# A change to a kernel

A Trainium2 kernel in raw Bass. Each change is traced through the code before it is run; then its result is given, and at the end why.

## The inputs

From the reference program:

~~~python
D_MODEL = 1024
BATCH = 1
SEQ = 256
DEPTH = 2
HGRN_HEADS = 4
HGRN_DIM = 128
HGRN_WIDTH = HGRN_HEADS * HGRN_DIM
RET_HEADS = 4
RET_DIM = 128
RET_WIDTH = RET_HEADS * RET_DIM
SWA_Q_HEADS = 8
SWA_KV_HEADS = 2
SWA_DIM = 64
SWA_Q_WIDTH = SWA_Q_HEADS * SWA_DIM
SWA_KV_WIDTH = SWA_KV_HEADS * SWA_DIM
WINDOW = 128
SWA_BLOCK = 128
N_BRANCHES = 3
CHUNK = 64
ROPE_THETA = 10000.0
N_MEM = 256
X_HEADS = 4
X_DIM = D_MODEL // X_HEADS
PEER_HEADS = 8
PEER_N_KEYS = 128
PEER_N_EXPERTS = PEER_N_KEYS * PEER_N_KEYS
PEER_TOPK = 16
PEER_QDIM = 256
PEER_HALF = PEER_QDIM // 2
PEER_TOK_BLOCK = 128
EPS = 1e-6
NEG_BIG = -1e30
TINY = 1e-30
IN_SIZES = (HGRN_WIDTH,) * 4 + (RET_WIDTH,) * 4 + (SWA_Q_WIDTH, SWA_KV_WIDTH, SWA_KV_WIDTH, N_BRANCHES * D_MODEL)
IN_COLS = int(sum(IN_SIZES))
IN_SPLITS = tuple(int(c) for c in np.cumsum(IN_SIZES)[:-1])
kernel_name = 'hybrid_hgrn2_retnet_swa_peer'
_drawn_inputs = setup_inputs
def setup_inputs(seed: int = 0) -> dict:
    key = jax.random.key(seed)
    ks = jax.random.split(key, 24)
    f32 = jnp.float32
    nrm = lambda k, shape, scale: jax.random.normal(k, shape, f32) * scale
    gain = lambda k, shape: 1.0 + 0.02 * jax.random.normal(k, shape, f32)
    offset = jax.random.randint(ks[2], (BATCH, 1), 0, 4096, dtype=jnp.int32)
    positions = offset + jnp.arange(SEQ, dtype=jnp.int32)[None, :]
    return {
        'x': nrm(ks[0], (BATCH, SEQ, D_MODEL), 1.0),
        'mem': nrm(ks[1], (BATCH, N_MEM, D_MODEL), 1.0),
        'positions': positions,
        'ln_mix': gain(ks[3], (DEPTH, D_MODEL)),
        'w_in': nrm(ks[4], (DEPTH, D_MODEL, IN_COLS), D_MODEL ** -0.5),
        'lb_param': nrm(ks[5], (DEPTH, HGRN_WIDTH), 1.0),
        'hgrn_norm': gain(ks[6], (DEPTH, HGRN_WIDTH)),
        'swa_sinks': nrm(ks[7], (DEPTH, SWA_Q_HEADS), 0.5),
        'w_br_hgrn': nrm(ks[8], (DEPTH, HGRN_WIDTH, D_MODEL), HGRN_WIDTH ** -0.5),
        'w_br_ret': nrm(ks[9], (DEPTH, RET_WIDTH, D_MODEL), RET_WIDTH ** -0.5),
        'w_br_swa': nrm(ks[10], (DEPTH, SWA_Q_WIDTH, D_MODEL), SWA_Q_WIDTH ** -0.5),
        'w_out': nrm(ks[11], (DEPTH, D_MODEL, D_MODEL), D_MODEL ** -0.5),
        'ln_xq': gain(ks[12], (DEPTH, D_MODEL)),
        'ln_xkv': gain(ks[13], (DEPTH, D_MODEL)),
        'w_xq': nrm(ks[14], (DEPTH, D_MODEL, D_MODEL), D_MODEL ** -0.5),
        'w_xk': nrm(ks[15], (DEPTH, D_MODEL, D_MODEL), D_MODEL ** -0.5),
        'w_xv': nrm(ks[16], (DEPTH, D_MODEL, D_MODEL), D_MODEL ** -0.5),
        'w_xo': nrm(ks[17], (DEPTH, D_MODEL, D_MODEL), D_MODEL ** -0.5),
        'ln_ffn': gain(ks[18], (DEPTH, D_MODEL)),
        'peer_wq': nrm(ks[19], (DEPTH, D_MODEL, PEER_HEADS * PEER_QDIM), D_MODEL ** -0.5),
        'peer_keys': nrm(ks[20], (DEPTH, 2, PEER_HEADS, PEER_N_KEYS, PEER_HALF), PEER_HALF ** -0.5),
        'peer_u': nrm(ks[21], (DEPTH, PEER_N_EXPERTS, D_MODEL), D_MODEL ** -0.5),
        'peer_v': nrm(ks[22], (DEPTH, PEER_N_EXPERTS, D_MODEL), PEER_HEADS ** -0.5),
        'ln_final': gain(ks[23], (D_MODEL,)),
    }
def setup_inputs(seed=0):
    import zlib
    import numpy as np
    out = dict(_drawn_inputs(seed))
    spreads = {}
    factors = {'swa_sinks': 4.165, 'ln_xq': 3.651, 'ln_xkv': 3.042, 'ln_final': 2.904}
    for name, (base, spread) in spreads.items():
        noise = np.random.default_rng([zlib.crc32(name.encode()), seed]).standard_normal(out[name].shape)
        drawn = base * np.exp(spread * noise) if base else spread * noise
        out[name] = jnp.asarray(drawn.astype(out[name].dtype))
    for name, factor in factors.items():
        out[name] = (out[name] * factor).astype(out[name].dtype)
    return out
~~~

## The kernel

This version passes the check below. Parts that the changes do not touch are left out, as marked.

~~~python
from contextlib import ExitStack
import numpy as np
import concourse.bass as bass
from concourse import mybir
ALU = mybir.AluOpType
ACT = mybir.ActivationFunctionType
AX = mybir.AxisListType
F32 = mybir.dt.float32
F32R = mybir.dt.float32r
BF16 = mybir.dt.bfloat16
I32 = mybir.dt.int32
U32 = mybir.dt.uint32
P = 128
D = 1024
KC = D // P
T = 256
# ... lines 17 to 21 left out
HEADS = 4
SWA_DIM = 64
N_MEM = 256
XH = 4
PH = 8
TOPK = 16
NK = 128
SLOTS = 4
AHEAD = 96
BATCH = 4
CHUNK = 16
CHUNKS = T // CHUNK
BATCHES = T // BATCH
GB = 8
PURE = 8
HEAD = 4
CANDS = HEAD * TOPK + (TOPK - HEAD) * HEAD
MIXED = 2
ALONE = PURE * SLOTS + 2
WOVEN = 28
TURN = 2 * AHEAD - NK
G_RQ, G_RK, G_RV, G_RG, G_SQ, G_SKV, G_HF, G_HQ, G_HI, G_HG = range(10)
G_GATE = 10
G_BR0, G_LATE, G_BR1, G_BR2 = 15, 16, 17, 18
G_BR = (G_BR0, G_BR1, G_BR2)
G_OUT, G_XK, G_XQ, G_XV, G_XO = 19, 21, 23, 25, 27
G_WQ = 29
G_AHEAD = 33
G_MAIN = G_AHEAD + AHEAD // SLOTS
N_MAIN = (NK - AHEAD) // 2
G_TAIL = G_MAIN + N_MAIN
N_TAIL = AHEAD // SLOTS
GROUPS = G_TAIL + N_TAIL
T_RQ, T_RV, T_RG, T_SQ, T_SKV, T_HF, T_HQ, T_HI, T_HG, T_GATE = 0, 8, 10, 14, 18, 20, 24, 28, 30, 34
T_LATE = 58
T_BR = (54, 62, 66)
T_OUT, T_XK, T_XQ, T_XV, T_XO, T_WQ, TILES = 70, 78, 86, 94, 98, 106, 122
P_RV, P_HI, P_XV, PAIRS = 0, 1, 2, 4
SQUARES = KC + KC + KC // 2
GATES_OF = (0, KC, 2 * KC)
LEVELS = (0, 1, 2, 4, 8, 16, 32, 64, 128)
def lay_constants():
    f = np.float32
    lin = np.arange(64, dtype=f) * (f(1) / f(63))
# ... lines 66 to 79 stand in the diff
    decay = np.zeros((P, HEADS, 3 * P))
    for h in range(HEADS):
        decay[:, h, 0:P] = np.where(t >= s, np.exp(gamma[h] * (t - s)), 0)
        decay[:, h, P:2 * P] = np.exp(gamma[h] * (t + P - s))
        decay[:, h, 2 * P:] = decay[:, h, 0:P]
    decay *= P ** -0.5
    level = np.zeros((P, 7, P), np.int32)
    for i, m in enumerate(LEVELS[1:8]):
        level[:, i] = (s // (2 * m) == t // (2 * m)) & ((s // m) % 2 == 0) & ((t // m) % 2 == 1)
    window = np.zeros((P, 3 * P), f)
    window[:, 0:P] = np.where(t <= s, 0, NEG_BIG)
# ... lines 91 to 97 stand in the diff
    ctx = ExitStack()
    with ctx:
        def sb(name, shape, dt=F32):
            return ctx.enter_context(nc.sbuf_tensor(name, shape, dt))
        sems = {}
        def sem(name):
            if name not in sems:
                sems[name] = ctx.enter_context(nc.semaphore(name))
            return sems[name]
        x = sb("x", [P, KC, T])
        ring = sb("ring", [P, SLOTS, D])
        w_hi = sb("w_hi", [P, SLOTS, D], F32R)
        w_lo = sb("w_lo", [P, SLOTS, D], F32R)
        h_r = sb("h_r", [P, 2, KC, T], F32R)
        with nc.sbuf_tensor("o_r", [P, 6144], F32R) as o_r:
            pass
        o_f = sb("o_f", [P, 6144])
        freq = sb("freq", [P, 2])
        ident = sb("ident", [P, P])
        iota = sb("iota", [P, P], BF16)
        iota_f = sb("iota_f", [P, P])
        ones = sb("ones", [P, P])
        zeros = sb("zeros", [P, P], BF16)
        smalls = sb("smalls", [P, DEPTH, 44])
        small = sb("small", [P, 44])
        gains = {"mix": 0, "xq": 8, "xkv": 16, "ffn": 24}
        hgain = small[:, 32:36]
        sink = small[:, 36:44]
        lower_all = sb("lower_all", [P, DEPTH, HEADS])
        low = sb("low", [P, HEADS])
        oml = sb("oml", [P, HEADS])
        eps_pair = sb("eps", [P, 2])
        eps, spare = eps_pair[:, 0:1], eps_pair[:, 1:2]
        rinv = sb("rinv", [P, T])
        minv = sb("minv", [P, N_MEM])
        negm = sb("negm", [P, 8])
        mx = sb("mx", [P, 8])
        rsum = sb("rsum", [P, 8])
        esink = sb("esink", [P, 8])
        with nc.sbuf_tensor("arena_r", [P, 27392], F32R) as arena_r:
            pass
        arena = sb("arena", [P, 27392])
        def part(at, *shape, dt=F32, of=arena):
            n = int(np.prod(shape)) // (2 if dt is BF16 else 1)
            v = of[:, at:at + n]
            if of is arena and dt is not F32:
                v = v.bitcast(dt)
            if len(shape) == 1:
                return v
            names = "abcd"[:len(shape)]
            return v.rearrange(f"p ({' '.join(names)}) -> p {' '.join(names)}",
                               **{k: n for k, n in zip(names, shape)})
        rq = part(0, HEADS, T)
        rk = part(1024, HEADS, T)
        rtmp = part(2048, HEADS, T)
        st = part(3072, HEADS, 3 * P)
        rv = part(4608, NT, 512)
        rg = part(5632, HEADS, T)
        rgs = part(6656, HEADS, T)
        hf = part(7680, HEADS, T)
        hq = part(8704, HEADS, T)
        hi = part(9728, NT, 512)
        hg = part(10752, HEADS, T)
        wqk = part(11776, 5, T)
        wv = part(14336, NT, P)
        gates = part(14592, 24, T)
        sv_cols = part(20480, T)
        decay = part(20736, HEADS, 3 * P)
        level_mask = part(22272, 7, P, dt=I32)
        window = part(23168, 3 * P)
        cosb = part(23552, 2, T)
        sinb = part(24064, 2, T)
# ... lines 170 to 176 stand in the diff
        cum = part(4608, 4 * T)
        kin = part(5632, 4 * T)
        hgs = rgs
        qin = part(13056, 4 * T)
        left = part(0, 4 * T)
        right = part(1024, 4 * T)
        span = part(2048, 4 * T)
        small_f = part(8704, 4 * T)
        hgo = part(2048, HEADS, T)
        square = part(14592, KC, T)
        h = part(16640, KC, T)
        xq = part(0, KC, T)
        xp = part(2048, 8, N_MEM)
        xpt = part(4096, XH, 2, T)
        mem = part(24832, KC, N_MEM)
        kT = part(11776, KC, N_MEM)
        xv = part(18688, NT, D)
        keys = part(20736, 2 * PH, NK)
        actv = part(0, AHEAD, T)
        kscore = part(10240, 2, NT, SLOTS, NK)
        pq = part(14336, 2 * SLOTS, T)
        cand = part(16640, PH, CANDS)
        candw = part(17536, PH, CANDS)
        hot = part(18688, P, TOPK)
        place = part(20736, 3, P)
        cidx = part(21760, PH, TOPK, dt=U32)
        cij = part(21888, 2, P, dt=U32)
        cbest = part(22272, NT, PH, TOPK)
        gsum = part(22528, NT, PH)
        work = part(22784, NT, SLOTS, NK)
        best = part(23808, NT, PH, 2, TOPK)
        idx = part(24320, NT, PH, 2, TOPK, dt=U32)
        sel = part(22784, NT, 3, P)
        col2 = part(26624, T)
        w_head_r = part(26880, T, of=arena_r)
        one1 = part(5120, 2, BATCH, P, of=o_r)
        one2 = part(24576, 2, BATCH, 2, P, of=arena_r)
        stage = part(1024, 2, NK, CHUNK, of=o_f)
        gate_tiles = part(1024, 2, CHUNKS, GB, CHUNK, of=o_f)
        y_rows = part(0, NT, D)
# ... lines 217 to 228 left out
        bank = ctx.enter_context(nc.psum_tensor("banks", [P, 8, 512], F32))
# ... lines 230 to 245 left out
        def pview(b, banks, pattern, **k):
            return bank[:, b:b + banks, :].rearrange("p b n -> p (b n)").rearrange(pattern, **k)
# ... lines 248 to 253 left out
        def table_out(parity):
            return pview(6 - 4 * parity, 2, "p (t u b) -> p t u b", t=BATCH, u=2)
# ... lines 256 to 258 left out
        def bc(ap, axis, n):
            s = list(ap.shape)
            s.insert(axis, n)
            return ap.unsqueeze(axis).to_broadcast(s)
# ... lines 263 to 268 left out
        def _(sp):
# ... lines 270 to 278 left out
            for dst, src in ((freq[:, :], a["c_freq"]), (ident[:, :], a["c_ident"]), (iota_f[:, :], a["c_iota"])):
                sp.dma_start(dst, src).then_inc(sem("consts"), 16)
# ... lines 281 to 285 left out
            for l in range(DEPTH):
# ... lines 287 to 322 left out
                if l + 1 == DEPTH:
                    sp.dma_start(gfin, a["gfin"].partition_broadcast(P).rearrange("p a d -> p (a d)")
# ... lines 325 to 346 left out
        def _(pe):
            pe.wait_ge(sem("setup_dve"), 1)
            for n in range(24):
                pe.matmul(bank[:, 1, :], zeros[:, :], bc(zeros[:, :], 1, 4), start=True, stop=True)
# ... lines 351 to 353 left out
            def rms_sums(src, chunks, ready, at, out):
                pe.wait_ge(ready, at)
                for k in range(chunks):
                    m = pe.matmul(out, ones[:, :], src[:, k, :], start=(k == 0), stop=(k == chunks - 1))
# ... lines 358 to 373 left out
            for l in range(DEPTH):
                def ev(name, n=1, per=1):
                    pe.wait_ge(sem(name), l * per + n)
# ... lines 377 to 382 left out
                def all_free(n):
                    pe.wait_ge(sem("bank_free"), l * TILES + n + 2)
# ... lines 385 to 390 left out
                def feature_tile(g, s, n, src, norm=None, pairs=None, parts=None):
                    wait_tile(g, s)
                    bank_free(n)
                    for k in range(KC):
# ... lines 395 to 397 left out
                            ev(parts, k + 1, KC)
                        if pairs and k % 2 == 0:
                            ev(pairs, k // 2 + 1, KC // 2)
                        m = product3(tile_out(s), weights(s, k), [v[:, k, :] for v in src], k == 0, k == KC - 1)
                    m.then_inc(sem(f"slot{s}_used"), 1)
                def wide_tile(g, s, n, src, pairs=None):
                    wait_tile(g, s)
                    bank_free(n)
                    for k in range(KC):
                        if pairs and k % 2 == 0:
                            ev(pairs, k // 2 + 1, KC // 2)
                        hi, lo = weights(s, k)
                        pe.matmul(wide_out(s), hi, src[:, :, k, :], start=(k == 0), stop=False)
                        m = pe.matmul(tile_out(s), lo, src[:, 0, k, :], start=False, stop=(k == KC - 1))
                    m.then_inc(sem(f"slot{s}_used"), 1)
                def token_group(g, n, src):
                    for s in range(SLOTS):
                        wait_tile(g, s)
                        for t in range(NT):
                            if s == 0:
                                bank_free(n + t)
                            for c in range(2):
                                k = 2 * s + c
                                m = product3(bank[:, 4 + t, :], [v[:, k, t * P:(t + 1) * P] for v in src],
                                             [w[:, s, c * 512:(c + 1) * 512] for w in (w_hi, w_lo)], k == 0, k == KC - 1)
                            if t:
                                m.then_inc(sem(f"slot{s}_used"), 1)
                            elif s == SLOTS - 1:
                                m.then_inc(sem("token_half"), 1)
                def group(g, n, tile, src):
                    for s in range(SLOTS):
                        tile(g, s, n + s, src)
                def groups(g0, count, n0, tile, src):
                    settle()
                    with pe.Fori(0, count) as i:
                        group(g0 + i, n0 + i * SLOTS, tile, src)
                settle()
                for t in range(2 * SLOTS):
                    feature_tile(G_RQ + t // SLOTS, t % SLOTS, T_RQ + t, u_r, parts=None if t else "u_ready")
                    if t == 0:
# ... lines 438 to 450 stand in the diff
                for hd in range(HEADS):
                    pe.matmul(bank[:, hd, 0:2 * P], rk[:, hd, 0:P], rq[:, hd, :], start=True, stop=True)
                    m = pe.matmul(bank[:, hd, 2 * P:3 * P], rk[:, hd, P:T], rq[:, hd, P:T], start=True, stop=True)
                m.then_inc(sem("ret_scored"), 1)
                group(G_SQ, T_SQ, feature_tile, hr)
                for s in range(2):
                    feature_tile(G_SKV, s, T_SKV + s, hr)
                for s in range(2, SLOTS):
                    wait_tile(G_SKV, s)
                    pe.sem_inc(sem(f"slot{s}_used"), 1)
                def weighted(values, out0):
                    for hd in range(HEADS):
                        o = pview(out0, 2, "p (h t) -> p h t", h=HEADS)[:, hd, :]
                        v = values[:, :, hd * P:(hd + 1) * P]
                        pe.matmul(o[:, 0:P], v[:, 0, :], st[:, hd, 0:P], start=True, stop=True)
                        pe.matmul(o[:, P:T], v[:, 0, :], st[:, hd, P:2 * P], start=True, stop=False)
                        m = pe.matmul(o[:, P:T], v[:, 1, :], st[:, hd, 2 * P:3 * P], start=False, stop=True)
                    return m
# ... lines 469 to 478 stand in the diff
                group(G_HF, T_HF, feature_tile, hr)
                ev("win_roped")
                ev("ret_squared")
                for j in range(2):
                    m = pe.matmul(bank[:, j, :], ones[:, :], rtmp[:, 2 * j:2 * j + 2, :], start=True, stop=True)
                m.then_inc(sem("ret_normsum"), 1)
                group(G_HQ, T_HQ, feature_tile, hr)
                def window_scores(half):
                    p0 = half * SWA_DIM
                    for j in range(4):
                        q = wqk[p0:p0 + SWA_DIM, j, :]
                        k = wqk[p0:p0 + SWA_DIM, 4, :]
                        pe.matmul(bank[:, j, 0:P], q[:, 0:P], k[:, 0:P], start=True, stop=True)
                        m = pe.matmul(bank[:, j, P:3 * P], q[:, P:T], k, start=True, stop=True)
                    m.then_inc(sem("win_scored"), 1)
                def window_turn(half):
                    ev("win_probs", half + 1, 2)
                    for j in range(4):
                        for n in range(3):
                            m = pe.transpose(bank[:, j, n * P:(n + 1) * P], wp[:, j, n * P:(n + 1) * P], ident[:, :])
                    m.then_inc(sem("win_turned"), 1)
                def window_values(half):
                    ev("win_turned_out", half + 1, 2)
                    p0 = half * SWA_DIM
                    o = pview(6, 2, "p (h t) -> p h t", h=4)
                    for j in range(4):
                        v = wv[:, :, p0:p0 + SWA_DIM]
                        pe.matmul(o[p0:p0 + SWA_DIM, j, 0:P], v[:, 0, :], wpt[:, j, 0:P], start=True, stop=True)
                        pe.matmul(o[p0:p0 + SWA_DIM, j, P:T], v[:, 0, :], wpt[:, j, P:2 * P], start=True, stop=False)
                        m = pe.matmul(o[p0:p0 + SWA_DIM, j, P:T], v[:, 1, :], wpt[:, j, 2 * P:3 * P],
                                      start=False, stop=True)
                    m.then_inc(sem("win_summed"), 1)
                ev("ret_rooted")
                ev("sv_out")
                window_scores(0)
                token_group(G_HI, T_HI, hr)
                ev("ret_out")
                if l == 0:
                    rms_sums(square, KC, sem("mem_squared"), 1, bank[:, 6, 0:T]).then_inc(sem("mem_summed"), 1)
                feature_tile(G_HG, 0, T_HG, hr)
# ... lines 519 to 532 left out
                def level(i, left=left, right=right):
                    ev("level_ready", i + 1, 9)
                    for j in range(HEADS * NT):
                        m = pe.matmul(pview(0, 2, "p (j t) -> p j t", j=8)[:, j, :], left[:, j * P:(j + 1) * P],
# ... lines 537 to 544 left out
                level(0, kin, qin)
                for q in range(12):
                    feature_tile(G_GATE + 2 + q // SLOTS, q % SLOTS, T_GATE + 8 + q, hr)
                    if q % 3:
                        i = q // 3 * 2 + q % 3
                        if i < 8:
                            level(i)
                        else:
                            level_across()
                def branch_group(b):
                    all_free(T_BR[b])
# ... lines 556 to 568 left out
                all_free(T_LATE)
# ... lines 570 to 587 left out
                for hd in range(XH):
                    all_free(T_XQ + 2 * hd + 2)
# ... lines 590 to 604 left out
                for k in range(KC):
                    if k in (0, 4):
                        all_free(T_XO - 2 if k == 0 else T_XO)
# ... lines 608 to 689 left out
                for b in range(4):
                    pe.matmul(bank[:, b, :], zeros[:, :], bc(zeros[:, :], 1, 4), start=True, stop=True)
# ... lines 692 to 696 left out
                def down(g, s, n, parity):
                    wait_tile(g, s)
                    pe.wait_ge(sem("gated"), l * NK + n + 1)
                    for t in range(NT):
                        for u, v in ((0, 0), (1, 0), (0, 1)):
                            for half in range(2):
                                m = pe.matmul(bank[:, 2 * t + half, :], gated_r[v][:, parity, t * P:(t + 1) * P],
                                              (w_hi, w_lo)[u][:, s, half * 512:(half + 1) * 512],
# ... lines 705 to 726 left out
        def _(act):
            def high_part(g, s):
                loaded(act, g, s)
                act.activation(w_hi[:, s, :], ring[:, s, :], ACT.Copy).then_inc(sem(f"high{s}"), 1)
            act.sem_inc(sem("bank_free"), 2)
            act.sem_inc(sem("up_free"), 2)
            act.sem_inc(sem("keys_out"), 2)
            act.sem_inc(sem("keys_read"), 2)
            act.sem_inc(sem("spread_free"), 2)
            for parity in range(2):
                act.sem_inc(sem(f"gates_kept{parity}"), 16)
            act.wait_ge(sem("lb_shifted"), 1)
            act.activation(lbp, lower_all[:, :, :], ACT.Exp).then_inc(sem("lb_exp"), 1)
            act.activation(spare[:, :], eps[:, :], ACT.Sqrt)
            def squares(b):
                act.activation(square[:, 2 * b:2 * b + 2, :], x[:, 2 * b:2 * b + 2, :], ACT.Square
                               ).then_inc(sem("squared"), 1)
            def unscaled_high(b, gain):
                for k in (2 * b, 2 * b + 1):
                    act.activation(u_r[0][:, k, :], x[:, k, :], ACT.Copy, scale=gain[:, k:k + 1]).then_inc(sem("u_high"), 1)
            high_part(0, 0)
            act.wait_ge(sem("small_loaded"), 16)
            for b in range(KC // 2):
                act.wait_ge(sem(f"x{2 * b}_loaded"), 16)
                unscaled_high(b, smalls[:, 0, 0:KC])
                if b:
                    squares(b - 1)
            high_part(0, 1)
            squares(KC // 2 - 1)
            high_part(0, 2)
            def take_root(n, b=6):
                act.wait_ge(sem("summed"), n + 1)
                act.activation(rinv[:, :], bank[:, b, 0:T], ACT.Sqrt, bias=eps[:, :], scale=1.0 / D
                               ).then_inc(sem("rooted"), 1)
            for l in range(DEPTH):
                def ev(name, n=1, per=1):
                    act.wait_ge(sem(name), l * per + n)
                def copied(n):
                    act.wait_ge(sem("bank_free"), l * TILES + n + 2)
                def split_next(g, s):
                    used(act, l * GROUPS + g, s)
                    high_part(l * GROUPS + g + 1, s)
                def parts(src, dst, made, at, per, done):
                    ev(made, at, per)
# ... lines 771 to 778 stand in the diff
                    split_next(G_RQ + t // SLOTS, t % SLOTS)
                    if t < SLOTS:
                        pair_high(0, t)
                    if t == SLOTS:
                        for dst, src in ((decay, a["c_decay"]), (level_mask, a["c_level"]), (window, a["c_window"])):
                            act.dma_start(dst, src).then_inc(sem("tables"), 16)
                        act.dma_start(mem, a["mem"]).then_inc(sem("mem_loaded"), 16)
                def evac(g, s, dst):
                    used(act, l * GROUPS + g, s)
                    act.activation(dst, tile_out(s).rearrange("p (a t) -> p a t", a=dst.shape[1]), ACT.Copy
                                   ).then_inc(sem("bank_free"), 1)
                    high_part(l * GROUPS + g + 1, s)
                def evac_low(g, s, dst):
                    used(act, l * GROUPS + g, s)
                    act.activation(dst, wide_out(s)[:, 1:2, :], ACT.Copy).then_inc(sem("low_out"), 1)
                    high_part(l * GROUPS + g + 1, s)
                def evac_group(g, out, n0=0):
                    for s in range(SLOTS):
                        evac(g, s, out(n0 + s))
                def evac_groups(g0, count, out):
                    with act.Fori(0, count) as i:
                        evac_group(g0 + i, out, i * SLOTS)
                def pass_group(g):
                    for s in range(SLOTS):
                        split_next(g, s)
                def by_feature(dst):
                    return lambda n: dst[:, bass.ds(n, 1), :]
                def token_half(t, g, n, dst):
                    if t == 0:
                        ev("token_half", n + 1, PAIRS)
                    else:
                        used(act, l * GROUPS + g, SLOTS - 1)
                    act.activation(dst(t), bank[:, 4 + t, :], ACT.Copy).then_inc(sem("bank_free"), 1)
                    if t:
                        high_part(l * GROUPS + g + 1, SLOTS - 1)
                def token_halves(g, n, dst):
                    for t in range(NT):
                        token_half(t, g, n, dst)
                ev("angles", 2, 4)
                act.activation(sinb[:, 0, :], sinb[:, 0, :], ACT.Sin).then_inc(sem("trig"), 1)
                act.activation(cosb[:, 0, :], cosb[:, 0, :], ACT.Sin).then_inc(sem("trig"), 1)
# ... lines 820 to 824 left out
                act.activation(sinb[:, 1, :], sinb[:, 1, :], ACT.Sin).then_inc(sem("trig"), 1)
                act.activation(cosb[:, 1, :], cosb[:, 1, :], ACT.Sin).then_inc(sem("trig"), 1)
                copied(T_SQ)
                act.activation(rgs, rg, ACT.Sigmoid).then_inc(sem("ret_sig"), 1)
                evac_group(G_SQ, by_feature(wqk))
                evac(G_SKV, 0, sv_cols.rearrange("p (a t) -> p a t", a=1))
                evac(G_SKV, 1, wqk[:, 4:5, :])
# ... lines 832 to 834 left out
                ro = pview(6, 2, "p (h t) -> p h t", h=HEADS)
# ... lines 836 to 840 left out
                act.activation(rrms, pview(0, 2, "p (h t) -> p h t", h=HEADS), ACT.Sqrt, bias=eps[:, :],
                               scale=1.0 / P).then_inc(sem("ret_rooted"), 1)
                evac_group(G_HQ, by_feature(hq))
                def window_exp(half, heads=range(4)):
                    ev("win_max", half + 1, 2)
                    for j in heads:
                        for t, (c0, c1) in enumerate(((0, P), (P, 3 * P))):
# ... lines 848 to 852 left out
                def window_turned(half):
                    ev("win_turned", half + 1, 2)
                    act.activation(wpt, bank[:, 0:4, 0:3 * P], ACT.Copy).then_inc(sem("win_turned_out"), 1)
                def window_out(half):
                    ev("win_summed", half + 1, 2)
                    p0 = half * SWA_DIM
                    act.activation(branch_r[0][p0:p0 + SWA_DIM, 1, :, :],
                                   pview(6, 2, "p (h t) -> p h t", h=4)[p0:p0 + SWA_DIM], ACT.Copy
# ... lines 861 to 874 left out
                for n, (dst, src, scale) in enumerate(((cum, hf, 1.0), (kin, hf, -1.0), (qin, hq, 1.0))):
                    act.activation(dst, src.rearrange("p h t -> p (h t)"), ACT.Sigmoid, scale=scale
# ... lines 877 to 1098 left out
                def y_out(t, half):
                    act.activation(y_rows[:, t, half * 512:(half + 1) * 512], bank[:, 2 * t + half, :], ACT.Copy
                                   ).then_inc(sem(f"y_out{t}{half}"), 1)
# ... lines 1102 to 1129 left out
        def _(dve):
            chained = [0]
            def link(ins):
                chained[0] += 1
                ins.then_inc(sem("setup_chain"), 1)
                dve.wait_ge(sem("setup_chain"), chained[0])
            dve.memset(eps[:, :], EPS)
            dve.memset(zeros[:, :], 0.0)
# ... lines 1138 to 1186 left out
            for l in range(DEPTH):
                def link(ins):
                    chained[0] += 1
                    ins.then_inc(sem("chain"), 1)
                    dve.wait_ge(sem("chain"), chained[0])
                def ev(name, n=1, per=1):
                    dve.wait_ge(sem(name), l * per + n)
# ... lines 1194 to 1197 left out
                def low_of(dst, src, hi, high, at, per, done):
                    ev(high, at, per)
                    dve.tensor_tensor(dst, src, hi, ALU.subtract).then_inc(sem(done), 1)
# ... lines 1201 to 1205 left out
                c2 = float(np.float32(two_pi - c1).view(np.uint32).__and__(np.uint32(0xFFFFF000)).view(np.float32))
                c3 = float(np.float32(two_pi - c1 - c2))
                magic = 1.5 * 2.0 ** 23
                pi = float(np.nextafter(np.float32(np.pi), np.float32(0)))
                def angle(n, dst, quarter):
                    link(dve.tensor_scalar(turn, ang, 1 / two_pi, quarter, ALU.mult, ALU.add))
                    link(dve.tensor_scalar(turn, turn, magic, None, ALU.add))
                    link(dve.tensor_scalar(turn, turn, magic, None, ALU.subtract))
                    link(dve.scalar_tensor_tensor(red, turn, -c1, ang, ALU.mult, ALU.add))
                    link(dve.scalar_tensor_tensor(red, turn, -c2, red, ALU.mult, ALU.add))
                    link(dve.scalar_tensor_tensor(red, turn, -c3, red, ALU.mult, ALU.add))
                    link(dve.tensor_scalar(red_p, red, quarter * two_pi, pi, ALU.add, ALU.min))
                    dve.tensor_scalar(dst[:, n, :], red_p, -pi, None, ALU.max).then_inc(sem("angles"), 1)
                    ev("angles", 2 * n + (1 if quarter == 0 else 2), 4)
                def scaled_evac(g, s, dst):
                    used(dve, l * GROUPS + g, s)
                    dve.tensor_tensor(dst, tile_out(s), rinv[:, :], ALU.mult).then_inc(sem("bank_free"), 1)
                def first_evac(t):
                    scaled_evac(G_RQ + t // SLOTS, t % SLOTS, part(0, 2 * HEADS, T)[:, t, :])
                def scaled_pair(b, gain):
                    for c in range(2):
                        k = 2 * b + c
                        ins = dve.scalar_tensor_tensor(pair_of(b)[:, c, :], x[:, k, :], gain[:, k:k + 1], rinv_p,
                                                       ALU.mult, ALU.mult)
                    ins.then_inc(sem("p_made"), 1)
                def pair_low(n, b):
                    low_of(hr[1][:, 2 * b:2 * b + 2, :], pair_of(b), hr[0][:, 2 * b:2 * b + 2, :], "p_high",
                           n * SLOTS + b + 1, 3 * SLOTS, "p_ready")
                invert(l * 3)
                first_evac(0)
                link(dve.tensor_copy(rinv_p, rinv[:, :]))
                scaled_pair(0, gain["mix"])
                low_whole(l * GROUPS, 3)
                first_evac(1)
                scaled_pair(1, gain["mix"])
                first_evac(2)
                pair_low(0, 0)
                scaled_pair(2, gain["mix"])
                first_evac(3)
                pair_low(0, 1)
# ... lines 1246 to 1252 stand in the diff
                pair_low(0, 3)
                angle(0, sinb, 0.0)
# ... lines 1255 to 1270 stand in the diff
                ev("ret_sig")
                link(dve.tensor_tensor(rgs, rgs, rg, ALU.mult))
                ev("ret_scored")
                out_of_banks(T_SQ)
# ... lines 1275 to 1283 stand in the diff
                dve.tensor_tensor(rrms, rrms, rgs, ALU.mult).then_inc(sem("ret_out"), 1)
                low_of(branch_r[1][:, 0, :, :], rrms, branch_r[0][:, 0, :, :], "branch_high", 1, 4, "branch_low")
                mx2 = mx[:, :].rearrange("p (j t) -> p j t", t=2)
                def window_low(half):
                    p0 = half * SWA_DIM
                    low_of(branch_r[1][p0:p0 + SWA_DIM, 1, :, :],
                           pview(6, 2, "p (h t) -> p h t", h=4)[p0:p0 + SWA_DIM],
                           branch_r[0][p0:p0 + SWA_DIM, 1, :, :], "branch_high", 2 + half, 4, "branch_low")
                def window_softmax(half, between=None):
                    ev("win_scored", half + 1, 2)
                    link(dve.scalar_tensor_tensor(wp, bank[:, 0:4, 0:3 * P], SWA_DIM ** -0.5, bc(window, 1, 4),
                                                  ALU.mult, ALU.add))
                    link(dve.tensor_reduce(mx2[:, :, 0], wp[:, :, 0:P], AX.X, ALU.max))
                    link(dve.tensor_reduce(mx2[:, :, 1], wp[:, :, P:3 * P], AX.X, ALU.max))
                    sk = bc(sink[:, half * 4:half * 4 + 4], 2, 2)
                    link(dve.tensor_tensor(mx2, mx2, sk, ALU.max))
                    link(dve.tensor_tensor(esink[:, :].rearrange("p (j t) -> p j t", t=2), sk, mx2, ALU.subtract))
                    dve.tensor_scalar(negm[:, :], mx[:, :], -1.0, None, ALU.mult).then_inc(sem("win_max"), 1)
                    if between:
                        between()
                    ev("win_exp", 9 * (half + 1), 18)
                    link(dve.tensor_tensor(rsum[:, :], rsum[:, :], esink[:, :], ALU.add))
                    link(dve.reciprocal(rsum[:, :], rsum[:, :]))
                    rs2 = rsum[:, :].rearrange("p (j t) -> p j t", t=2)
                    link(dve.tensor_tensor(wp[:, :, 0:P], wp[:, :, 0:P], bc(rs2[:, :, 0], 2, P), ALU.mult))
                    dve.tensor_tensor(wp[:, :, P:3 * P], wp[:, :, P:3 * P], bc(rs2[:, :, 1], 2, 2 * P), ALU.mult
                                      ).then_inc(sem("win_probs"), 1)
                window_softmax(0)
                ev("hgrn_sig", 3, 4)
                c3d = cum.rearrange("p (h t) -> p h t", h=HEADS)
                k3d = kin.rearrange("p (h t) -> p h t", h=HEADS)
                for hd in range(HEADS):
                    dve.tensor_scalar(c3d[:, hd, :], c3d[:, hd, :], oml[:, hd:hd + 1], low[:, hd:hd + 1],
                                      ALU.mult, ALU.add)
                    link(dve.tensor_scalar(k3d[:, hd, :], k3d[:, hd, :], oml[:, hd:hd + 1], None, ALU.mult))
                link(dve.tensor_scalar(cum, cum, TINY, None, ALU.max))
                link(dve.scalar_tensor_tensor(qin, hq.rearrange("p h t -> p (h t)"), P ** -0.5, qin, ALU.mult, ALU.mult))
                link(dve.tensor_scalar(small_f, cum, 2.0 ** -40, 2.0 ** 60, ALU.is_lt, ALU.mult))
                dve.scalar_tensor_tensor(cum, small_f, 1.0, cum, ALU.max, ALU.mult).then_inc(sem("forget"), 1)
                dve.sem_inc(sem("level_ready"), 1)
                def log_sums():
# ... lines 1325 to 1328 left out
                scored = pview(0, 2, "p (h n t) -> p h n t", h=HEADS, n=2)
                def halves(v, m):
                    return v.rearrange("p (b s m) -> p b s m", s=2, m=m)
                def span_of(m):
                    c = halves(cum, m)
                    dve.tensor_tensor(halves(span, m)[:, :, 0, :], bc(c[:, :, 0, m - 1], 2, m), c[:, :, 0, :],
                                      ALU.subtract).then_inc(sem("span_ready"), 1)
                def take_level(i):
                    ev("level_scored", i + 1, 9)
                    if i == 0:
                        return dve.tensor_tensor(st2, scored, bc(bc(ident[:, :], 1, 2), 1, HEADS), ALU.mult)
                    settle()
                    return dve.copy_predicated(st2, bc(bc(level_mask[:, i - 1, :], 1, 2), 1, HEADS), scored)
# ... lines 1342 to 1351 left out
                for i, m in enumerate(LEVELS):
# ... lines 1353 to 1361 left out
                    if i < 8:
                        c = halves(cum, m)
                        link(dve.tensor_tensor(c[:, :, 1, :], c[:, :, 1, :], bc(c[:, :, 0, m - 1], 2, m), ALU.add))
# ... lines 1365 to 1369 left out
                def gate_branch(b, tiles=range(SLOTS)):
                    g0 = GATES_OF[b]
                    ev("gates_ready", b + 1, 3)
                    for s in tiles:
# ... lines 1374 to 1390 left out
                for hd in range(HEADS):
                    ins = dve.tensor_scalar(hgs[:, hd, :], hgs[:, hd, :], hgain[:, hd:hd + 1], None, ALU.mult)
                link(ins)
                ev("hgrn_squared")
                summed = pview(6, 2, "p (h t) -> p h t", h=HEADS)
# ... lines 1396 to 1402 left out
                dve.tensor_tensor(hgo, summed, bc(rinv[:, :], 1, HEADS), ALU.mult).then_inc(sem("hgrn_out"), 1)
# ... lines 1404 to 1429 left out
                def add_low(n, dst):
                    ev("low_out", n + 1, 2 * KC)
                    k = n % KC
                    dve.tensor_tensor(dst[:, k, :], tile_out(k), dst[:, k, :], ALU.add).then_inc(sem("bank_free"), 1)
# ... lines 1434 to 1457 left out
                dve.tensor_tensor(xp, xp, bc(rsum[:, :], 2, N_MEM), ALU.mult).then_inc(sem("x_probs"), 1)
# ... lines 1459 to 1513 left out
                for t in range(NT):
                    dve.tensor_copy(idx_p, idx[:, t])
                    link(dve.tensor_copy(best_p, best[:, t]))
                    for c0, i0, i1, j1 in ((0, 0, HEAD, TOPK), (HEAD * TOPK, HEAD, TOPK, HEAD)):
                        ins = dve.tensor_tensor(
                            cand[:, :, c0:c0 + (i1 - i0) * j1].rearrange("p h (i j) -> p h i j", j=j1),
                            bc(best_p[:, :, 0, i0:i1], 3, j1), bc(best[:, t, :, 1, 0:j1], 2, i1 - i0), ALU.add)
                    link(ins)
# ... lines 1522 to 1524 left out
                    dve.tensor_tensor(cbest[:, t], cbest[:, t], bc(top, 2, TOPK), ALU.subtract
# ... lines 1526 to 1539 left out
                    for side in range(2):
                        link(dve.tensor_tensor(hot, bc(place[:, side, :], 2, TOPK), bc(iota_p, 1, P), ALU.is_equal))
                        hot4 = hot.rearrange("p (h k) i -> p h k i", h=PH)
                        link(dve.tensor_tensor(hot4, hot4, bc(idx_p[:, :, side, :], 2, TOPK), ALU.mult))
                        link(dve.tensor_reduce(sel[:, t, side, :], hot, AX.X, ALU.add))
                        if t == NT - 1:
# ... lines 1546 to 1549 left out
                            dve.tensor_tensor(sel[:, side, 2, :].rearrange("p (h k) -> p h k", h=PH), cbest[:, side],
                                              bc(top_p[:, side * PH:(side + 1) * PH], 2, TOPK), ALU.mult).then_inc(sem("selected"), 1)
                def one_hots(i, j, parity):
                    dve.wait_ge(sem("spread"), l * BATCHES + i * (BATCHES // MIXED) + j + 1)
                    dve.tensor_tensor(one1[:, parity], bc(iota_f[:, :], 1, BATCH),
                                      bc(bank[:, bass.ds(i, 1), j * BATCH:(j + 1) * BATCH].rearrange("p a t -> p (a t)"), 2, P),
                                      ALU.is_equal)
                    for t in range(BATCH):
                        at = bass.ds(i * P + j * BATCH + t, 1)
                        ins = dve.scalar_tensor_tensor(one2[:, parity, t], bc(iota_f[:, :], 1, 2), col2[:, at],
# ... lines 1560 to 1562 left out
                    ins.then_inc(sem("hot_ready"), 1)
# ... lines 1564 to 1646 left out
                if l + 1 == DEPTH:
                    dve.wait_ge(sem("gfin_loaded"), 16)
                    for t in range(NT):
                        dve.wait_ge(sem("row_rooted"), t + 1)
                        link(dve.reciprocal(mx[:, t:t + 1], mx[:, t:t + 1]))
                        for half in range(2):
                            cols = slice(half * 512, half * 512 + 512)
                            dve.scalar_tensor_tensor(y_rows[:, t, cols], bank[:, 2 * t + half, :], mx[:, t:t + 1], gfin[:, cols],
# ... lines 1655 to 1678 left out
def kernel(x, mem, positions, ln_mix, w_in, lb_param, hgrn_norm, swa_sinks, w_br_hgrn, w_br_ret, w_br_swa, w_out,
# ... lines 1680 to 1686 left out
    def tiles(w):
# ... lines 1688 to 1693 left out
    pair = np.concatenate([np.r_[j * SWA_DIM:(j + 1) * SWA_DIM, (j + 4) * SWA_DIM:(j + 5) * SWA_DIM] for j in range(4)])
    for l in range(DEPTH):
# ... lines 1696 to 1699 left out
        hq, hf, hi, hg, rq, rk, rv, rg, sq, sk, sv, gl = np.split(w, np.cumsum([512] * 9 + [P, P]), axis=1)
        gl = np.roll(gl, -D, axis=1)
        late = (GATES_OF[2] + SLOTS) * P
        for g, part in ((G_RQ, rq), (G_RK, rk), (G_RG, rg), (G_SQ, sq[:, pair]), (G_HF, hf), (G_HQ, hq),
                        (G_HG, hg), (G_GATE, gl[:, :late]), (G_LATE, gl[:, late:]), (G_XK, w_xk[l]), (G_OUT, w_out[l]),
                        (G_XQ, w_xq[l]), (G_XO, w_xo[l]), (G_WQ, peer_wq[l])):
            put(g, tiles(np.asarray(part)))
        for g, part in ((G_RV, rv), (G_HI, hi), (G_XV, w_xv[l])):
            put(g, token_tiles(np.asarray(part)))
        for s, part in enumerate((sv, sk, sk, sk)):
            put(G_SKV, tiles(part), s)
        for b, part in enumerate((w_br_ret[l], np.asarray(w_br_swa[l])[pair], w_br_hgrn[l])):
            t = tiles(np.asarray(part)).reshape(4, 2, P, 512).transpose(0, 2, 1, 3).reshape(4, P, D)
# ... lines 1713 to 1721 left out
    small = np.concatenate(
        [by_chunk(v) for v in (ln_mix, ln_xq, ln_xkv, ln_ffn, hgrn_norm)]
        + [np.broadcast_to(np.asarray(swa_sinks)[:, None, :], (DEPTH, P, 8))], axis=2)
    arrays = {
        "x": np.ascontiguousarray(np.asarray(x)[0].reshape(T, KC, P).transpose(2, 1, 0)),
        "mem": np.ascontiguousarray(np.asarray(mem)[0].reshape(N_MEM, KC, P).transpose(2, 1, 0)),
        "pos": np.asarray(positions),
# ... lines 1729 to 1744 left out
~~~

## The check

Each version is built for the chip and then run in the instruction-level simulator with its race detector on. The run must end, and the outputs must be finite and agree with the reference within bounds. A version can fail by a data race, a semaphore race, a deadlock, NaN or inf, wrong values, a read of memory that it has not written, or a refusal by the build. The simulator fills memory that was never written with NaN and refuses most reads of bytes that still belong to an earlier tile.

## Change 1, to the kernel above

~~~diff
--- before.py
+++ after.py
@@ -66,14 +66,7 @@
     lin[-1] = 1
     ret = (10000.0 ** (-lin.astype(np.float64))).astype(f)
     swa = (10000.0 ** (-np.arange(0, SWA_DIM, 2) / SWA_DIM)).astype(f)
-    freq = np.stack([np.tile(ret, 2), np.tile(swa, 4)], 1)
-    def rotation(dim):
-        r = np.zeros((P, P), f)
-        for p in range(P):
-            half = (p % dim) < dim // 2
-            r[p + dim // 2 if half else p - dim // 2, p] = -1.0 if half else 1.0
-        return r
-    rot = np.stack([rotation(P), rotation(SWA_DIM)], 1)
+    freq = np.stack([np.concatenate([ret, -ret]), np.tile(np.concatenate([swa, -swa]), 2)], 1).astype(f)
     s = np.arange(P)[:, None]
     t = np.arange(P)[None, :]
     gamma = np.log(1.0 - 2.0 ** (-5.0 - np.arange(HEADS)))
@@ -91,7 +84,7 @@
     window[:, P:2 * P] = np.where(t > s, 0, NEG_BIG)
     window[:, 2 * P:] = window[:, 0:P]
     return {
-        "c_freq": freq, "c_rot": rot, "c_decay": decay.astype(f), "c_level": level, "c_window": window,
+        "c_freq": freq, "c_decay": decay.astype(f), "c_level": level, "c_window": window,
         "c_ident": np.eye(P, dtype=f), "c_iota": np.broadcast_to(np.arange(P, dtype=f), (P, P)).copy(),
     }
 def build(nc, a):
@@ -170,7 +163,6 @@
         ang = part(2304, T)
         red = part(2816, T)
         posi = part(2816, T, dt=I32)
-        rot = part(24576, 2, P)
         rrms = rq
         wp = st
         wpt = part(0, 4, 3 * P)
@@ -438,13 +430,6 @@
                         folded_pairs(l) if l else rms_pairs(0, 0)
                         pe.wait_ge(sem("consts"), N_CONST)
                 ev("p_ready", SLOTS, 3 * SLOTS)
-                ev("rope_tables", 32, 32)
-                for n, src in enumerate((rq, rk)):
-                    for j in range(2):
-                        all_free(T_RQ + (HEADS if n == 0 else HEADS + 2 * j + 2))
-                        m = pe.matmul(bank[:, 2 * n + j, :], rot[:, 0, :], src[:, 2 * j:2 * j + 2, :],
-                                      start=True, stop=True)
-                    m.then_inc(sem("ret_rotated"), 1)
                 token_group(G_RV, T_RV, hr)
                 group(G_RG, T_RG, feature_tile, hr)
                 ev("ret_roped")
@@ -469,10 +454,6 @@
                 ev("ret_decayed")
                 weighted(rv, 6).then_inc(sem("ret_summed"), 1)
                 all_free(T_HF)
-                for j in range(2):
-                    pe.matmul(bank[:, j, :], rot[:, 1, :], wqk[:, 2 * j:2 * j + 2, :], start=True, stop=True)
-                pe.matmul(bank[:, 2, 0:T], rot[:, 1, :], wqk[:, 4, :], start=True, stop=True
-                          ).then_inc(sem("win_rotated"), 1)
                 for t in range(NT):
                     m = pe.transpose(bank[:, 3, t * P:(t + 1) * P], sv_cols[:, t * P:(t + 1) * P], ident[:, :])
                 m.then_inc(sem("sv_turned"), 1)
@@ -771,8 +752,8 @@
                     act.activation(dst, src, ACT.Copy).then_inc(sem(done), 1)
                 def pair_high(n, b):
                     parts(pair_of(b), hr[0][:, 2 * b:2 * b + 2, :], "p_made", n * SLOTS + b + 1, 3 * SLOTS, "p_high")
-                for dst, src in ((posi, a["pos"].partition_broadcast(P).rearrange("p a t -> p (a t)")), (rot, a["c_rot"])):
-                    act.dma_start(dst, src).then_inc(sem("rope_tables"), 16)
+                act.dma_start(posi, a["pos"].partition_broadcast(P).rearrange("p a t -> p (a t)")
+                              ).then_inc(sem("pos_loaded"), 16)
                 split_next(-1, 3)
                 take_root(l * 3, 0)
                 for t in range(2 * SLOTS):
@@ -1246,7 +1227,7 @@
                 scaled_pair(3, gain["mix"])
                 first_evac(4)
                 pair_low(0, 2)
-                ev("rope_tables", 32, 32)
+                ev("pos_loaded", 16, 16)
                 link(dve.tensor_copy(posf, posi))
                 link(dve.tensor_scalar(ang, posf, freq[:, 0:1], None, ALU.mult))
                 first_evac(5)
@@ -1255,16 +1236,19 @@
                 first_evac(6)
                 first_evac(7)
                 angle(0, cosb, 0.25)
-                def rope(dst, rotated, n, tiles):
-                    link(dve.tensor_tensor(rotated, rotated, bc(sinb[:, n, :], 1, tiles), ALU.mult))
+                def rope(dst, rotated, n, tiles, dim):
+                    half = dim // 2
+                    for p0 in range(0, P, half):
+                        p1 = p0 + half if p0 % dim == 0 else p0 - half
+                        ins = dve.tensor_tensor(rotated[p0:p0 + half], dst[p1:p1 + half],
+                                                bc(sinb[p1:p1 + half, n, :], 1, tiles), ALU.mult)
+                    link(ins)
                     link(dve.tensor_tensor(dst, dst, bc(cosb[:, n, :], 1, tiles), ALU.mult))
                     return dve.tensor_tensor(dst, dst, rotated, ALU.add)
                 out_of_banks(T_RV)
                 ev("trig", 2, 4)
-                ev("ret_rotated", 1, 2)
-                link(rope(rq, pview(0, 2, "p (h t) -> p h t", h=HEADS), 0, HEADS))
-                ev("ret_rotated", 2, 2)
-                rope(rk, pview(2, 2, "p (h t) -> p h t", h=HEADS), 0, HEADS).then_inc(sem("ret_roped"), 1)
+                link(rope(rq, pview(0, 2, "p (h t) -> p h t", h=HEADS), 0, HEADS, P))
+                rope(rk, pview(2, 2, "p (h t) -> p h t", h=HEADS), 0, HEADS, P).then_inc(sem("ret_roped"), 1)
                 link(dve.tensor_scalar(ang, posf, freq[:, 1:2], None, ALU.mult))
                 angle(1, sinb, 0.0)
                 angle(1, cosb, 0.25)
@@ -1275,9 +1259,9 @@
                 ev("tables", 48, 48)
                 dve.tensor_tensor(st, bank[:, 0:4, 0:3 * P], decay, ALU.mult).then_inc(sem("ret_decayed"), 1)
                 out_of_banks(T_HF)
-                ev("win_rotated")
                 ev("trig", 4, 4)
-                rope(wqk, pview(0, 3, "p (h t) -> p h t", h=6)[:, 0:5, :], 1, 5).then_inc(sem("win_roped"), 1)
+                ev("ret_decayed")
+                rope(wqk, pview(0, 3, "p (h t) -> p h t", h=6)[:, 0:5, :], 1, 5, SWA_DIM).then_inc(sem("win_roped"), 1)
                 ev("ret_rooted")
                 link(dve.reciprocal(rrms, rrms))
                 link(dve.tensor_tensor(rrms, rrms, pview(6, 2, "p (h t) -> p h t", h=HEADS), ALU.mult))
~~~

### Trace

1. Hunks in order.
 - `lay_constants`: `rot` goes; `freq` stays [128, 2], but its rows carry signs: column 0 is `[ret, -ret]`, column 1 `[swa, -swa]` twice.
 - The constants dictionary loses `c_rot`.
 - The view `rot = part(24576, 2, P)` goes.
 - PE loses the wait on `rope_tables`, three `all_free` counts per layer, and the rotation matmuls into banks 0-3 with `ret_rotated`.
 - PE loses the window rotation into banks 0-2 with `win_rotated`; the `sv_cols` transposes into bank 3 stay.
 - ACT issues one DMA, `posi`, on `pos_loaded`.
 - DVE waits `ev("pos_loaded", 16, 16)`.
 - `rope` gains `dim` and makes the half exchange from SBUF into PSUM with partition slices. Two `ret_rotated` waits go.
 - The window rope loses `win_rotated` and gains `ev("ret_decayed")`.

2. Signs. The old matmul gives out[p] = sum over r of rot[r, p]·src[r]: -src[p+half] in a first half, +src[p-half] in a second, then times sin at p. The new code multiplies `dst[p1:p1 + half]` by `sinb[p1:p1 + half, n, :]`. With dim 128, p0 = 0 gives p1 = 64, where freq is -ret, so sin is negated: -src·sin. p0 = 64 has 64 % 128 != 0, so p1 = 0: +src·sin. Frequencies match across the halves. Both signs agree with the old result.

3. The dim 64 case: half = 32, p0 = 0, 32, 64, 96 gives p1 = 32, 0, 96, 64. `np.concatenate([swa, -swa])` is 64 long and tiled twice gives 128 rows; rows 32-63 and 96-127 are negative. The same pairing holds in each 64-row head.

4. Does cosine survive negative angles? `angle` computes turn = ang/2π + quarter, rounds through `magic` (1.5·2^23, good for both signs), subtracts turn·2π in three parts, adds quarter·2π, and clamps with `min` pi and `max` -pi. At ang = -4000 the residue still lies near [-π, π], and cos(-x) = cos(x). No row loses accuracy beyond the old rounding.

5. Operand legality. Each exchange has two SBUF inputs, both starting at p1, hence in one quadrant; the Trainium skill's VectorE page names different start quadrants as the hang case, and that is absent. The output is fp32 in PSUM, a 4-byte write that VectorE may make. Slices are 64 rows at 0 or 64, or 32 rows at 0, 32, 64, 96. Shapes: [64, 4, 256] against `bc` of [64, 256] on axis 1; for the window [32, 5, 256]. They agree. `pview(0, 3, ..., h=6)[:, 0:5]` covers banks 0, 1 and half of 2.

6. Who writes `rq` and `rk` before the new reads? `first_evac(0..7)` on DVE itself, each incrementing `bank_free`. Then the linked operations of `angle(0, cosb, 0.25)` follow, with `out_of_banks(T_RV)`. The definition of `out_of_banks` is left out. Even without it, the links of `angle` wait on later DVE instructions than tile 7's evacuation, and the queue is strict FIFO. `sinb[:, 0]` comes from ACT, covered by `ev("trig", 2, 4)`. Old tile data cannot be read there.

7. Could PE be in banks 0-3 while DVE writes them? The location of `tile_out` is left out. The printed lines limit it: `token_group` uses banks 4 and 5, and `weighted(rv, 6)` leaves a result in 6-7 that DVE reads after PE has run all of `group(G_HF, ...)`. In the passing code, `group(G_RG, ...)` also ran while DVE used the rotated values in 0-3 before `ret_roped`. So feature tiles stay out of 0-3 and 6-7, leaving 4-5. During the first ropes PE is in those banks. The next PE use of 0-3 is the scoring, after `ev("ret_roped")`, which rides on the last operation of the second rope; the first was linked. That closes it.

8. Among the earlier users of banks 0-3: the warmup in bank 1 and the mean-square sum in bank 0, read by ACT in `take_root(l * 3, 0)`. DVE has passed `invert(l * 3)` and seven evacuations of later PE matmuls. The Trainium skill states that matmuls complete in program order. In layer 1 the readers of banks 2 and 3 from the end of layer 0 are in omitted lines; nothing printed leaves one open.

9. The removed `all_free(8)` also held back `token_group(G_RV)`. Can an ACT increment of `bank_free` for a token half meet a wait meant for DVE's tile 7? The body of PE's `bank_free` is left out. With two alternating banks and an initial credit of 2, token tile 8 needs evacuations through tile 6, and token tile 9 needs tile 7. The loop is s outer, t inner, so t = 1 at s = 0 precedes `token_half` at s = 3. In addition, ACT's printed order has `ev("angles", 2, 4)` before the omitted evacuation lines, and the second `angles` increment follows `first_evac(7)` on DVE. The count stays ordered.

10. Window rope. DVE reads scores from banks 0-3 into `st` with `ret_decayed`, passes `out_of_banks(T_HF)`, `ev("trig", 4, 4)` and `ev("ret_decayed")`, then writes banks 0-2. Its own read has completed; per-layer count l+1 is exact. PE has finished scoring (`ret_scored`) and now touches bank 3 for `sv_cols` and 6-7 for `weighted`: other banks. `wqk` comes from ACT tiles 14-17 and 19, all below T_HF = 20, which `out_of_banks(T_HF)` covers if it is the DVE twin of `all_free`, as its uses show. PE returns to banks 0-1 only after `ev("win_roped")`.

11. Did `win_rotated` or `ret_rotated` protect anything else? They stopped DVE from changing `rq`, `rk`, `wqk` under PE's rotation reads; those reads are gone. Completion of `weighted` over `st` before `wp = st` is overwritten comes through `ret_rooted`, then `win_scored`. In `arena`, `angle(1, ...)` writes only scratch at 2048-3071 and the tables.

12. Inside `rope`, only the last exchange is linked. The others write disjoint partitions earlier in the same FIFO queue, the habit also seen in `for hd in range(HEADS): ins = ...` with `link(ins)`. The in-place cosine product follows the link, so no exchange still reads `dst`.

13. `pos_loaded`: one DMA of 16 per layer, waits 16 and 32. The next layer's DMA sits behind ACT's `ev("angles", 2, 4)`, whose increments follow DVE's wait on `pos_loaded`, so no two are in flight. `posi` keeps its place, and `red` overwrites it only after the linked copy to `posf`. `rot` has no remaining printed reader, and `c_rot` was not among the `consts` DMAs shown.

14. Forecast: a pass. The riskiest new access is DVE writing banks 0-2 for the window rope, closed by `ev("ret_decayed")`, with `win_roped` behind it. Residual doubt lies in the omitted bodies of `out_of_banks` and `tile_out`, and in the end of layer 0.

Verdict before the run: it passes the check (chance of passing: 88 in 100).

### Result

The version passed the check. It also gave the right result on a Trainium2 chip.

## Why change 1 passed

A near version failed with a data race:

~~~text
RaceCondition: Single-core race (core 0)
WRITE(banks) without proper synchronization with prior op READ(banks) which is DVE instruction #99, but this WRITE is only synchronized with DVE instructions through #98.
Prior Instruction I-14981 : DVE TensorTensor wait:S[tables]>=48 out=[dt.float32@arena_set+3072:[[27392, 128], [1, 1536]]] in=[dt.float32@banks_set:[[4096, 128], [512, 4], [1, 384]], dt.float32@arena_set+20736:[[27392, 128], [1, 1536]]] op=AluOpType.mult  update:S[ret_decayed]++1
[cut]
~~~

From that version to this one:

~~~diff
--- before.py
+++ after.py
@@ -1261,4 +1261,5 @@
                 out_of_banks(T_HF)
                 ev("trig", 4, 4)
+                ev("ret_decayed")
                 rope(wqk, pview(0, 3, "p (h t) -> p h t", h=6)[:, 0:5, :], 1, 5, SWA_DIM).then_inc(sem("win_roped"), 1)
                 ev("ret_rooted")
~~~

The place most easily broken is the window rope. Its first exchange now makes DVE itself write banks 0-2. The last DVE access there is `dve.tensor_tensor(st, bank[:, 0:4, 0:3 * P], decay, ALU.mult)`, which reads banks 0-3 and increments `ret_decayed`, not the chain semaphore.

Before the change, PE waited on `ev("ret_decayed")` before `weighted(rv, 6)`, then ran the rotation matmuls and raised `win_rotated`. DVE's wait on that carried the completion of its own read back to it. The change deletes that path. The surviving `out_of_banks(T_HF)` and `ev("trig", 4, 4)` did not supply it, as the near run shows. The added `ev("ret_decayed")` does.

The near version lacks only that line. Its message names the multiply by its `tables` wait, the read of `banks_set` and the `ret_decayed` update. It says the later write is synchronized only through #98, not #99. The message does not print the writing instruction; it is likely the first window exchange. The rule, from the message, is that a DVE write needs a wait or an explicit drain that covers an earlier DVE read of the same bytes, program order not sufficing.

The signs also hold: sine and source both come from `p1`, whose negated frequencies replace the -1 entries of the rotation matrix.

The trace in hindsight. The forecast was right. Step 10 decided it: it found the DVE read of banks 0-3 before the write to banks 0-2 and named `ev("ret_decayed")`. Step 11 is narrow: it lists what `win_rotated` protected without its role in carrying the completion of DVE's read, which step 10 covers. Steps 6 to 10 lean partly on the left-out `out_of_banks`, `bank_free` and `tile_out`, and step 11's scratch range on the left-out placing of `turn` and `red_p`. The simulator pass settles those doubts for the race detector and the values; the separate chip run shows a right result there. The near version on a chip is not run.

To carry over. When a matmul between two accesses by the same Vector queue to a PSUM bank is removed, check whether its semaphore also carried completion of the earlier read, and that a wait or an explicit drain still covers that read before the new write.
